# A change to a kernel

A Trainium2 kernel in raw Bass. Each change is traced through the code before it is run; then its result is given, and at the end why.

## The inputs

From the reference program:

~~~python
D_MODEL = 1024
BATCH = 1
SEQ = 1024
DEPTH = 1
DEC_BATCH = 8
DEC_SEQ = 1
PAST_LEN = 256
PAGE_SIZE = 128
N_HEADS = 8
HEAD_DIM = 64
V_DIM = 2 * HEAD_DIM
QK_WIDTH = N_HEADS * 2 * HEAD_DIM
ATTN_WIDTH = N_HEADS * V_DIM
ROPE_THETA = 10000.0
Q_BLOCK = 128
POOL_WINDOWS = (2, 4, 8, 16)
POOL_GROUPS = len(POOL_WINDOWS)
POOL_GROUP_DIM = 128
POOL_WIDTH = POOL_GROUPS * POOL_GROUP_DIM
POOL_OUT_DIM = D_MODEL // POOL_GROUPS
POOL_BUF = max(POOL_WINDOWS) - 1
N_BRANCHES = 2
IN_COLS = 2 * QK_WIDTH + ATTN_WIDTH + POOL_WIDTH + N_BRANCHES * D_MODEL
N_GROUPS = 4
EXPERTS_PER_GROUP = 4
N_EXPERTS = N_GROUPS * EXPERTS_PER_GROUP
TOP_K_IN_GROUP = 2
EXPERT_FF = D_MODEL // 4
LN_EPS = 1e-5
SUBLN_EPS = 1e-5
N_MOD = 6
kernel_name = "hybrid_pool_diffattn_hmoe_decode_step"
~~~

The reference program's inputs, by name, type and shape:

~~~text
x_prompt: float32 [1, 1024, 1024]
x_sample: float32 [8, 1, 1024]
cache_k: float32 [1, 20, 128, 8, 2, 64]
cache_v: float32 [1, 20, 128, 8, 128]
state_pool: float32 [1, 8, 15, 512]
page_table: int32 [8, 2]
c_prompt: float32 [1, 1024]
c_sample: float32 [8, 1024]
w_ada: float32 [1, 1024, 6144]
b_ada: float32 [1, 6144]
w_in: float32 [1, 1024, 5632]
lambda_q1: float32 [1, 64]
lambda_k1: float32 [1, 64]
lambda_q2: float32 [1, 64]
lambda_k2: float32 [1, 64]
subln_g: float32 [1, 128]
w_pool: float32 [1, 4, 128, 256]
pool_scale: float32 [1, 1024]
w_out: float32 [1, 1024, 1024]
ln1_g: float32 [1, 1024]
ln1_b: float32 [1, 1024]
w_group: float32 [1, 1024, 4]
b_group: float32 [1, 4]
w_router: float32 [1, 1024, 16]
b_router: float32 [1, 16]
w_e_gate: float32 [1, 16, 1024, 256]
w_e_up: float32 [1, 16, 1024, 256]
w_e_down: float32 [1, 16, 256, 1024]
ln2_g: float32 [1, 1024]
ln2_b: float32 [1, 1024]
~~~

## The kernel

This version passes the check below. Parts that the changes do not touch are left out, as marked.

~~~python
from contextlib import ExitStack
import numpy as np
import concourse.bass as bass
from concourse import mybir
F32 = mybir.dt.float32
F32R = mybir.dt.float32r
BF16 = mybir.dt.bfloat16
I32 = mybir.dt.int32
U32 = mybir.dt.uint32
ALU = mybir.AluOpType
ACT = mybir.ActivationFunctionType
AX = mybir.AxisListType
# ... lines 13 to 16 left out
NS = 8
# ... lines 18 to 81 left out
    def __init__(self, sem, per, first=0):
        self.sem, self.per, self.first = sem, per, first
    def wait(self, eng, h, k):
        eng.wait_ge(self.sem, h * self.per + (self.first + k + 1))
# ... lines 86 to 89 left out
        self.sem, self.last = sem, last
    def wait(self, eng, value):
        eng.wait_ge(self.sem, self.last + value)
class Chain:
    def __init__(self, eng, sem):
        self.eng, self.sem, self.base, self.n = eng, sem, 0, 0
# ... lines 96 to 118 left out
def _build(nc, ctx, I, O):
# ... lines 120 to 150 left out
    T0 = ctx.enter_context(nc.psum_tensor("T0", [P, 512], F32))
# ... lines 152 to 177 left out
    rstd1 = smp.take(1)
# ... lines 179 to 296 left out
    kout = f.take(SEQ, 8, P)
    vt32 = f.take(SEQ, 8, P)
    KV = f.take(16 * P, 16, P)
    q32, k32, v32 = f.take(T), f.take(T), f.take(T)
    assert f.at - 3 * T >= ada_one + KC * AW // 2 - KC * P
    swp = [f.take(PIECE) for _ in range(2)]
    wraw2 = [f.take(KC * P, KC, P) for _ in range(2)]
    wraw = wraw2
    assert f_pool <= f.at - 2 * KC * P and f.at - KC * P <= NF - 1344
    kvso = f.take(P)
    vso, kso = kvso[0:NS, :], kvso[32:32 + NS, :]
    ps32 = f.take(PAST + 2)
    os32 = ps32[:, 0:P]
    W8 = f.take(128, 16, 8)
    Bd = sqr[:, 0:1024].rearrange("p (b f) -> p b f", b=8)
    r2 = Pool_(R, NR)
    r2.at = r_heads
    qhl = [r2.take(SEQ) for _ in range(2)]
    khl = [r2.take(SEQ) for _ in range(2)]
    vhl = [r2.take(SEQ, 8, P) for _ in range(2)]
    wt = [[r2.take(512, 2, 256) for _ in range(2)] for _ in range(2)]
    def ev(name, per, first=0):
        return Event(sem(name), per, first)
    s_ready, smax, exp_done, comb = ev("s_ready", 8), ev("smax", 8), ev("exp_done", 8), ev("comb", 8)
    t_ready, wt_hi, wt_lo, pv_done = ev("t_ready", 10), ev("wt_hi", 10), ev("wt_lo", 10), ev("pv_done", 10)
    o_copied = ev("o_copied", 4)
    kt_ready, kt_copied = ev("kt_ready", 5), ev("kt_copied", 5)
    qk_hi, qk_lo, v_hi, v_lo = ev("qk_hi", 1), ev("qk_lo", 1), ev("v_hi", 1), ev("v_lo", 1)
    bd_done, qbc_ready, sT_done, sT_ready = ev("bd_done", 1), ev("qbc_ready", 1), ev("sT_done", 1), ev("sT_ready", 1)
    smx_done, sexp_done, pn_done = ev("smx_done", 1), ev("sexp_done", 1), ev("pn_done", 1)
    qbc_used = ev("qbc_used", 2)
    pnT_ready, w8_done, os_ready, os_copied = ev("pnT_ready", 1), ev("w8_done", 1), ev("os_ready", 1), ev("os_copied", 1)
    osT_ready, osT_copied = ev("osT_ready", 1), ev("osT_copied", 1)
    sq_done, ms_ready, ln_done, rst_done = ev("sq_done", 1), ev("ms_ready", 3), ev("ln_done", 3), ev("rst_done", 1)
    gate0_used = ev("gate0_used", 3)
    merged = ev("merged", 1)
    k_landed, v_landed = sem("kpages_landed"), sem("vpages_landed")
    poolc_landed = sem("poolc_landed")
    mg_st = sem("merged_stored")
    kout_st, vout_st, kvs_st = sem("kout_stored"), sem("vout_stored"), sem("kvs_stored")
    def at(a, n=D):
        return F[:, a:a + n]
    mt32 = [at(a).rearrange("p (k n) -> p k n", k=KC) for a in (0, 1024, 2064)]
    x3 = [at(3088), at(4112)]
    y3 = at(5136)
    x1t = [at(6160), at(17128)]
    g1b, l1g, l1b, sc2b, sh2b = at(7872), at(18160), at(16096), at(19192), at(20216)
# ... lines 344 to 349 stand in the diff
    wrgv = f.take(KC * 20, KC, 20)
    brg = f.take(20)
    rlv = f.take(180, 9, 20)
    wrg_wide = [F[:, 21240 + 20 * k:21240 + 20 * k + 32] for k in range(KC)]
    lane_sum, lane_sel = [at(7344 + P * i, P) for i in range(2)], at(7600, 20)
    lane_bank = [OB[:, 256 + P * i:256 + P * i + P] for i in range(2)]
    lanes_ready, lanes_copied = Again(pnT_ready.sem, H), Again(w8_done.sem, H)
    assert f.at <= NF - 18 * SLOT_TILES - P
    r3 = Pool_(R, NR)
    wo = [r3.take(KC * D, KC, D) for _ in range(2)]
    r3.at = 2 * KC * T
    mhl = [[r3.take(D, KC, P) for _ in range(2)] for _ in range(3)]
    WB = [AB[:, :], S[:, 0:1024], S[:, 1024:2048]]
    off3 = resum[:, 0:1]
    TABLES = 13
    def at3(n):
        t = NT if n == 0 else n - 1
        return t, NS if n == 0 else P
    wo_landed = [Again(ld_ada[i], 32 * ABUF.count(i)) for i in range(3)] + [Again(swap_landed[i], 64 * 3 * H) for i in range(2)]
    x3_landed, X3 = pool_st, 16 * 4
    off3_done, norm3_done = Again(comb.sem, 8 * H), Again(wt_hi.sem, 10 * H)
    mb_hi, mb_lo = Again(v_hi.sem, H), Again(bd_done.sem, H)
    wo_hi, wo_lo = sem("wo_hi"), sem("wo_lo")
    tab_landed = sem("tab_landed")
    m_landed = [Again(sem(f"m_landed{i}"), 0) for i in range(2)] + [Again(state_st, 16)]
    m_hi, m_lo = sem("m_hi"), sem("m_lo")
    wout_ready, wout_used = sem("wout_ready"), sem("wout_used")
    var_done, std_done = sem("var_done"), sem("std_done")
    h2_done = sem("h2_done")
    x1_st, h2_st = [sem(f"x1_st{i}") for i in range(2)], [sem(f"h2_st{i}") for i in range(2)]
    h2T_ready, h2T_copied, rl_ready = sem("h2T_ready"), sem("h2T_copied"), sem("rl_ready")
    x1_ready = sem("x1_ready")
    w12 = sb("w12", [P, 18], F32)
    w1c, w2c = w12[:, 0:9], w12[:, 9:18]
    slot = [sb(f"slot{i}", [P, 9], U32) for i in range(2)]
    idxs = sb("idxs", [P, SLOT_TILES], U32)
    wslot = sb("wslot", [P, SLOT_TILES], F32)
    ws_ready, ws_copied = sem("ws_ready"), sem("ws_copied")
    te = sb("te", [1, 32], I32)
    route_exp, route_exp_done = sem("route_exp"), sem("route_exp_done")
    m_mask, pos_ready, slots_done = sem("m_mask"), sem("pos_ready"), sem("slots_done")
    onehots, idx_ready = sem("onehots"), sem("idx_ready")
    f = Pool_(F, NF)
    M1, M2, M12, slotf = [f.take(144, 9, 16) for _ in range(4)]
    cnt = f.take(16)
    base = f.take(17)
    tef = f.take(32 * 16, 32, 16)
# ... lines 397 to 502 left out
    def _(sp):
        with nc.allow_non_contiguous_dma(reason="small tables by feature"):
# ... lines 505 to 599 left out
            def columns3(n):
                b, (t, rows) = n % 3, at3(n)
# ... lines 602 to 607 left out
            def rows3(n):
                t, rows = at3(n)
# ... lines 610 to 633 left out
            def last_tables():
# ... lines 635 to 637 left out
                table(l1b, I["ln1_b"].to_broadcast([P, D]))
                os_ready.wait(sp, H - 1, 0)
                table(g1s[0:NS, :], mod_d[1:9, 2 * D:3 * D])
                table(sc2s[0:NS, :], mod_d[1:9, 4 * D:5 * D])
# ... lines 642 to 644 left out
                for k, dst, src in ((5, l1g, I["ln1_g"]), (6, sc2b, mod_d[0:1, 4 * D:5 * D]), (7, sh2b, mod_d[0:1, 3 * D:4 * D])):
# ... lines 646 to 648 left out
                table(sh2s[0:NS, :], mod_d[1:9, 3 * D:4 * D])
# ... lines 650 to 693 left out
            sp.wait_ge(h2_done, 1)
# ... lines 695 to 703 left out
            for b in range(2):
                sp.wait_ge(x1_st[b], 16 * (5 if b == 0 else 4))
# ... lines 706 to 768 left out
    def _(pe):
# ... lines 770 to 998 left out
        def unit(n, k, halves=(0, 1)):
            rows = at3(n)[1]
# ... lines 1001 to 1108 left out
            unit(1, k)
        squares(H - 1)
        for k in range(5, 7):
            unit(1, k)
        for k in range(7):
            unit(2, k, (1,))
        unit(0, 7)
        for k in range(7):
            unit(2, k, (0,))
        for n in range(1, 3):
            unit(n, 7)
        def project(n, q, ks):
            b = n % 3
            if q == 0 and ks[0] == 0:
                pe.wait_ge(m_hi, n + 1)
                pe.wait_ge(m_lo, n + 1)
                pe.wait_ge(wout_used, n - 2)
            for k in ks:
                last = mm3(WB[b][:, 512 * q:512 * q + 512], [m[:, k, :] for m in mhl[b]],
                           [w[:, k, 512 * q:512 * q + 512] for w in wo], start=(k == 0), stop=(k == KC - 1))
            if q == 1 and ks[-1] == KC - 1:
                last.then_inc(wout_ready, 1)
        def turn_rows3(n, c, bank):
            rows = at3(n)[1]
            if c == 0:
                pe.wait_ge(h2_done, n + 1)
            if bank is T0:
                pe.wait_ge(h2T_copied, 2 * n + c)
            for k in range(4 * c, 4 * c + 4):
                last = tr(bank[:, (k % 4) * P:(k % 4) * P + rows], h2t[n % 2][0:rows, k * P:(k + 1) * P], ident[0:rows, 0:rows])
            last.then_inc(h2T_ready, 1)
        def router(n):
            rows = at3(n)[1]
            pe.wait_ge(h2T_copied, 2 * n + 2)
            if n >= 2:
                lanes_copied.wait(pe, n - 1)
            for r in range(2):
                for j in range(4):
                    last = mm(lane_bank[n % 2][32 * j:32 * j + 32, 0:rows], wrg_wide[4 * r + j], h2T[:, 4 * r + j, 0:rows],
                              start=(r == 0), stop=(r == 1), skip_group_check=True)
            last.then_inc(lanes_ready.sem, 1)
        def logits(n):
            t, rows = at3(n)
            lanes_copied.wait(pe, n + 1)
            mm(OB[0:rows, 20 * t:20 * t + 20], lane_sum[n % 2][:, 0:rows], lane_sel, start=True, stop=True, skip_group_check=True).then_inc(rl_ready, 1)
        ta, tb = (lambda n: turn_rows3(n, 0, T0)), (lambda n: turn_rows3(n, 1, T0))
        pe.wait_ge(tab_landed, 16 * TABLES)
        BETWEEN = {4: ((), (lambda: ta(0),), (), (lambda: tb(0),)),
                   5: ((lambda: router(0),), (lambda: ta(1), lambda: logits(0)), (lambda: tb(1),), (lambda: router(1),)),
                   6: ((lambda: ta(2), lambda: logits(1)), (lambda: tb(2),), (lambda: router(2),), (lambda: ta(3), lambda: logits(2))),
                   7: ((lambda: tb(3),), (lambda: router(3),), (lambda: logits(3),), (lambda: ta(4),)),
                   8: ((lambda: tb(4),), (lambda: router(4),), (lambda: ta(5), lambda: logits(4)), (lambda: tb(5),))}
        for n in range(3, 9):
            for e in range(4):
                project(n, e // 2, range(4 * (e % 2), 4 * (e % 2) + 4))
                for extra in BETWEEN.get(n, ((),) * 4)[e]:
                    extra()
        router(5)
        for n in (6, 7):
            ta(n)
            tb(n)
            logits(n - 1)
            router(n)
        pe.wait_ge(wout_used, 8)
        turn_rows3(8, 0, T0)
        turn_rows3(8, 1, Sb[0])
        logits(7)
        router(8)
        logits(8)
        pe.wait_ge(m_mask, 1)
        mm(TB[1][:, 0:160], onesb[:, :], Mb[:, :], start=True, stop=True)
        mm(T0[:, 0:160], trib[:, :], Mb[:, :], start=True, stop=True).then_inc(pos_ready, 1)
        for c in range(2):
            pe.wait_ge(onehots, c + 1)
            for t in range(NT + 1):
                n, rows = 9 * c + t, P if t < NT else NS
                last = mm(OB[:, 0:SLOT_TILES], row_hot[0:rows, n, :], tile_tok[0:rows, n, :], start=(n == 0), stop=(n == 17))
        last.then_inc(idx_ready, 1)
        stage_end(pe, 1)
        def turn_rows(n, b, landed, later):
            pe.wait_ge(xg_landed[b], landed)
            if later:
                pe.wait_ge(hg_lo, 2 * n)
            for k in range(KC):
                last = tr(TB[k // 4][:, (k % 4) * P:(k % 4 + 1) * P], xg[b][:, k * P:(k + 1) * P], ident)
                if k == 3:
                    last.then_inc(xgT_ready, 1)
            last.then_inc(xgT_ready, 1)
        def gate_up(n, b, later):
            pe.wait_ge(hg_hi, n * 2 + 2)
            pe.wait_ge(hg_lo, n * 2 + 2)
            if later:
                pe.wait_ge(av_done, n - 1)
            for q in range(2):
                pe.wait_ge(g_hi, n * 4 + (2 * q + 2))
                pe.wait_ge(g_lo, n * 2 + (q + 1))
                pe.wait_ge(u_lo, n * 2 + (q + 1))
                for k in range(4 * q, 4 * q + 4):
                    last = mm3(Sb[b], [x[:, k, :] for x in hg[b]], [w[:, k, :] for w in gu[b]], start=(k == 0), stop=(k == KC - 1))
            last.then_inc(gu_used, 1)
        def turn_act(n, later):
            pe.wait_ge(av_done, n + 1)
            if later:
                pe.wait_ge(avT_lo, n)
            for c in range(2):
                last = tr(PB[:, c * P:(c + 1) * P], av[:, c * P:(c + 1) * P], ident)
            last.then_inc(avT_ready, 1)
        def down(n, b, later):
# ... lines 1217 to 1227 left out
        def tile4(n, b, landed, before, more=True):
# ... lines 1229 to 1268 left out
    def _(act):
# ... lines 1270 to 1273 left out
        def act_(out, in_, func=ACT.Copy, **kw):
            return nc.scalar.activation(out, in_, func, **kw)
# ... lines 1276 to 1311 left out
        def pool_rows(g):
            for c in range(2):
# ... lines 1314 to 1316 left out
                for s in range(3):
                    n = 3 * ch + s
                    act.wait_ge(pool_ready, n + 1)
                    act_(poolo[c][:, s * PIECE:(s + 1) * PIECE], POOLBANK[n][:, 0:PIECE], ACT.Copy, scale=pscale[:, ch:ch + 1])\
# ... lines 1321 to 1335 left out
        def take(g):
# ... lines 1337 to 1351 left out
            elif n < 12:
# ... lines 1353 to 1360 left out
                act_(gate0[turn % 2] if h < H - 1 else q32[:, cols], bank, ACT.Tanh, scale=0.5).then_inc(piece_copied.sem, 1)
            else:
                act_((gate1 if h < H - 1 else k32)[:, cols], bank, ACT.Tanh, scale=0.5).then_inc(piece_copied.sem, 1)
# ... lines 1364 to 1382 left out
        def operands_qk(h):
# ... lines 1384 to 1386 left out
            act_(qhl[0], q32[:, 0:SEQ], ACT.Copy, scale=SCALE)
# ... lines 1388 to 1393 left out
        def exps(h, i):
# ... lines 1395 to 1398 left out
            act_(Pr[:, 0, 0:L], S[:, 0:L], ACT.Exp, bias=nmax[:, 0:1], accum_out=esum[:, 0:1])
            act_(Pr[:, 1, 0:L], S[:, SEQ:SEQ + L], ACT.Exp, bias=nmax[:, 1:2], accum_out=esum[:, 1:2]).then_inc(exp_done.sem, 1)
# ... lines 1401 to 1416 left out
        def inverse_rms(h):
            for c in range(3):
                ms_ready.wait(act, h, c)
                act_(sqr[:, c * PIECE:(c + 1) * PIECE], (SQBANK if h < H - 1 else SQLAST)[c][:, 0:PIECE], ACT.Ln, scale=1.0 / P, bias=const("eps")).then_inc(ln_done.sem, 1)
            ln_done.wait(act, h, 2)
            act_(sqr, sqr, ACT.Exp, scale=-0.5).then_inc(rst_done.sem, 1)
        def page_exps(h):
            smx_done.wait(act, h, 0)
            act_(ps32[0:16, 0:PAST + 1], TB[0][0:16, 0:PAST + 1], ACT.Exp, scale=SCALE, bias=snm[0:16, :], accum_out=sss[0:16, :]).then_inc(sexp_done.sem, 1)
# ... lines 1426 to 1438 left out
        def merged_hi(n):
            rows = at3(n)[1]
# ... lines 1441 to 1445 left out
        def last_hi(n):
            t, rows = at3(n)
# ... lines 1448 to 1535 left out
                    page_exps(h)
                    filler()
                    if h == H - 1:
                        merged_hi(0)
                        w_out_hi(1)
                        w_out_hi(2)
                if i == 6:
                    weights(h, 3)
                    exps(h, i)
                    filler()
                    weights(h, 4)
                    filler()
                    if h == H - 1:
                        w_out_hi(3)
                        w_out_hi(4)
                        merged_hi(1)
                if i == 7:
                    weights(h, 5)
                    if h < H - 1:
                        operands_qk(h + 1)
                    exps(h, i)
                    filler()
                    outputs(h, 2)
                    sample_rows(h)
                    filler()
                    if h == H - 1:
                        w_out_hi(5)
                    sample_columns(h)
        for n in range(6, 10):
            weights(H - 1, n)
            if n < 8:
                w_out_hi(n)
        outputs(H - 1, 3)
        squares(H - 1)
        merged_hi(2)
        inverse_rms(H - 1)
        merged.wait(act, H - 1, 0)
        for n in range(3):
            last_hi(n)
        def tile3(n):
            m_landed[n % 3].wait(act, 16 * (n // 3 + 1))
            act.wait_ge(wout_ready, n - 2)
            act_(mhl[n % 3][0], mt32[n % 3]).then_inc(m_hi, 1)
        def deviation(n):
            rows = at3(n)[1]
            act.wait_ge(var_done, n + 1)
            act_(rstd1[0:rows, :], mv[0:rows, 1:2], ACT.Sqrt, bias=const("eps")[0:rows, :]).then_inc(std_done, 1)
# ... lines 1583 to 1589 stand in the diff
            act.dma_start(x1_d[t * P:t * P + rows, :], x1t[n % 2][0:rows, :]).then_inc(x1_st[n % 2], 16)
        def h2_store(n):
            t, rows = at3(n)
            act.wait_ge(h2_done, n + 1)
            act.dma_start(h2_d[t * P:t * P + rows, :], h2t[n % 2][0:rows, :]).then_inc(h2_st[n % 2], 16)
        def columns(n, c, bank):
            rows = at3(n)[1]
            act.wait_ge(h2T_ready, 2 * n + c + 1)
            if n:
                lanes_ready.wait(act, n)
            act_(h2T[:, 4 * c:4 * c + 4, 0:rows], bank[:, :].rearrange("p (a b) -> p a b", a=4)[:, :, 0:rows]).then_inc(h2T_copied, 1)
        def lanes(n):
            rows = at3(n)[1]
            lanes_ready.wait(act, n + 1)
            if n >= 2:
                act.wait_ge(rl_ready, n - 1)
            act_(lane_sum[n % 2][:, 0:rows], lane_bank[n % 2][:, 0:rows]).then_inc(lanes_copied.sem, 1)
        def ca(n):
            if n:
                lanes(n - 1)
            columns(n, 0, T0)
        def cb(n):
            columns(n, 1, T0)
        tile3(3)
        deviation(0)
        normal(0)
        tile3(4)
        x1_store(0)
        deviation(1)
        normal(1)
        tile3(5)
        h2_store(0)
        x1_store(1)
        ca(0)
        deviation(2)
        normal(2)
        tile3(6)
        cb(0)
        h2_store(1)
        x1_store(2)
        ca(1)
        deviation(3)
        normal(3)
        tile3(7)
        cb(1)
        h2_store(2)
        x1_store(3)
        ca(2)
        deviation(4)
        normal(4)
        tile3(8)
        cb(2)
        h2_store(3)
        x1_store(4)
        ca(3)
        cb(3)
        deviation(5)
        normal(5)
        h2_store(4)
        x1_store(5)
        ca(4)
        deviation(6)
        normal(6)
        h2_store(5)
        cb(4)
        x1_store(6)
        ca(5)
        deviation(7)
        normal(7)
        cb(5)
        h2_store(6)
        ca(6)
        cb(6)
        x1_store(7)
        deviation(8)
        normal(8)
        h2_store(7)
        ca(7)
        cb(7)
        h2_store(8)
        ca(8)
        columns(8, 1, Sb[0])
        lanes(8)
        x1_store(8)
        act.wait_ge(route_exp, 1)
        act_(rt36[0], rt36[1], ACT.Exp).then_inc(route_exp_done, 1)
        act.wait_ge(route_exp, 2)
        act_(r9[2], r9[3], ACT.Exp).then_inc(route_exp_done, 1)
        act.wait_ge(route_exp_done, 2)
        act.wait_ge(h2T_copied, 18)
        def gate_up_hi(n, b, landed):
            act.wait_ge(e_landed[b], landed)
            for q in range(2):
                k = slice(4 * q, 4 * q + 4)
                act_(gu[b][0][:, k, 0:FF], raw_g[b][:, k, :]).then_inc(g_hi, 1)
                act_(gu[b][0][:, k, FF:2 * FF], raw_u[b][:, k, :]).then_inc(g_hi, 1)
        def silu4(n, b, later):
            act.wait_ge(gu_used, n + 1)
            if later:
                act.wait_ge(av_done, n)
            act_(silu, Sb[b][:, 0:FF], ACT.Silu).then_inc(silu_ok, 1)
        def rows_out(n, b, i, st):
            act.wait_ge(dn_used, n + 1)
            if st is not None:
                act.wait_ge(y_st[b], st)
            act_(yv[b], S[:, 1024:2048], ACT.Copy, scale=wslot[:, bass.ds(i + b * HALF, 1)] if not isinstance(i, int) else wslot[:, i + b * HALF:i + b * HALF + 1]).then_inc(y_copied, 1)
            act.wait_ge(y_copied, n + 1)
            act.dma_start(y_d[bass.ds((i + b * HALF) * P, P), :], yv[b]).then_inc(y_st[b], 16)
        def act_hi(n, later):
            act.wait_ge(avT_ready, n + 1)
            if later:
                act.wait_ge(dn_used, n)
            act_(aT[0], PB[:, 0:FF].rearrange("p (a b) -> p a b", a=2)).then_inc(avT_hi, 1)
        def rows_hi(n, b):
            for q in range(2):
                act.wait_ge(xgT_ready, n * 2 + (q + 1))
                act_(hg[b][0][:, 4 * q:4 * q + 4, :], TB[q][:, :].rearrange("p (a b) -> p a b", a=4)).then_inc(hg_hi, 1)
        def down_hi(n, b, landed, later):
            act.wait_ge(d_landed[b], landed)
            if later:
                act.wait_ge(dn_used, n - 1)
            for c in range(2):
                act_(dn[b][0][:, c, :], raw_d[b][:, c, :]).then_inc(dn_hi, 1)
        def tile4(n, b, i, before, more=True):
            if more:
                rows_hi(n + 1, 1 - b)
            if before >= 1:
                act_hi(n - 1, before >= 2)
            if before >= 2:
# ... lines 1719 to 1741 left out
        def total(t):
            rows = P if t < NT else NS
            sum5.wait(act, t + 1)
            act_(x5[t][0:rows, :], WB[t % 3][0:rows, :], ACT.Identity, accum_out=total5[t % 3][0:rows, :]).then_inc(total_done.sem, 1)
        def squared(t):
            rows = P if t < NT else NS
            mean_done.wait(act, t + 1)
            act_(WB[t % 3][0:rows, :], WB[t % 3][0:rows, :], ACT.Square, bias=nmean5[t % 3][0:rows, :], accum_out=square5[t % 3][0:rows, :]).then_inc(square_done.sem, 1)
            square_done.wait(act, t + 1)
            act_(rstd5[t % 3][0:rows, :], square5[t % 3][0:rows, :], ACT.Sqrt, scale=1.0 / D, bias=const("eps")[0:rows, :]).then_inc(std5.sem, 1)
# ... lines 1752 to 1758 left out
    def _(dve):
        V = Chain(dve, v_chain)
        TT, TS, STT = nc.vector.tensor_tensor, nc.vector.tensor_scalar, nc.vector.scalar_tensor_tensor
# ... lines 1762 to 1764 left out
        def mark(ins, semaphore, value):
            ins.then_inc(semaphore, 1)
            dve.wait_ge(semaphore, value)
        def rsum(out, in_):
            return nc.vector.tensor_reduce(out, in_, AX.X, ALU.add)
# ... lines 1770 to 1778 left out
        def h_part(m):
# ... lines 1780 to 1782 left out
            mark(TS(h32[m % 2], TB[m % 2][:, :], modT[:, 8 + m // 2, 0:1], modT[:, m // 2, 0:1], ALU.mult, ALU.add), h_full, m + 1)
        def ada_sum(n, bank):
            dve.wait_ge(ada_done, n + 1)
            for j in range(LANES):
                cols = slice(LW * j, LW * j + LW)
                last = TT(modrow[ABUF[n]][0:9, cols], bank[32 * j:32 * j + 9, 0:LW], badab[ABUF[n]][0:9, cols], ALU.add)
            mark(last, ada_row, n + 1)
        def mod_columns(n):
            c = CHUNK[n]
            dve.wait_ge(modT_done, n + 1)
            mark(TS(modT[:, 2 * c:2 * c + 2, :], OB[:, 0:18].rearrange("p (a b) -> p a b", a=2), 1.0 if c >= 4 else 0.0, None, ALU.add),
# ... lines 1794 to 1804 left out
        mark(rsum(lamt[:, 2:4], lamv[:, 0:2, :]), lam_sum, 1)
# ... lines 1806 to 1810 left out
        mark(TT(hs32, hs32, modT[:, 0:8, 1:9], ALU.add), hs_ready, 1)
# ... lines 1812 to 1815 left out
        V(TT(coef, coef, const("coef_a"), ALU.add))
# ... lines 1817 to 1826 left out
        mark(nc.vector.tensor_copy(stall, TB[0][:, 0:480].rearrange("p (g n) -> p g n", g=4)), stT_copied, 1)
        def pooled_rows(g, win):
# ... lines 1829 to 1831 left out
            for l in range(g + 1):
                w, dst = 1 << l, (sA, sB)[l % 2]
                V(TT(dst[:, 16:16 + SEQ], cur[:, 16:16 + SEQ], cur[:, 16 - w:16 - w + SEQ], ALU.add))
# ... lines 1835 to 1839 left out
            V(TT(ssum, ssum, us, ALU.add))
            mark(STT(out=pooled[:, SEQ:T], in0=ssum, scalar=1.0 / win, in1=us, op0=ALU.mult, op1=ALU.subtract), pooled_done, g + 1)
            dve.wait_ge(pl_hi, 2 * g + 1)
            mark(TT(wpr[1], wp32[:, g, :], wpr[0].bitcast(F32), ALU.subtract), pool_split, 2 * g + 1)
            dve.wait_ge(pl_hi, 2 * g + 2)
            mark(TT(plr[1], pooled, plr[0].bitcast(F32), ALU.subtract), pool_split, 2 * g + 2)
        for g, win in enumerate(WIN):
            pooled_rows(g, win)
        def rope(g):
# ... lines 1849 to 1855 left out
            TT(rows, rows, other, ALU.add).then_inc(piece_rope.sem, 1)
# ... lines 1857 to 1882 left out
        def combine(h, i):
# ... lines 1884 to 1896 left out
            STT(out=w, in0=Pr[:, 1, 0:L], scalar=resum[:, 1:2], in1=w, op0=ALU.mult, op1=ALU.add).then_inc(comb.sem, 1)
# ... lines 1898 to 1910 left out
                V(rsum(sT[:, j, :].rearrange("p (b m) -> p b m", m=2),
                       KV.rearrange("p (b j) (m d) -> p b j m d", j=2, m=2)[:, :, j]))
            V(TT(qs, qs, ks, ALU.mult))
            TT(sE, qs.rearrange("p (b o) -> p b o", o=1).to_broadcast([P, 8, 2]),
               const("half").rearrange("p (o m) -> p o m", o=1).to_broadcast([P, 8, 2]), ALU.mult).then_inc(sT_done.sem, 1)
        def page_max(h):
            sT_ready.wait(dve, h, 0)
            V(rmax(snm[0:16, :], TB[0][0:16, 0:PAST + 1]))
            TS(snm[0:16, :], snm[0:16, :], -SCALE, None, ALU.mult).then_inc(smx_done.sem, 1)
        def page_weights(h):
            sexp_done.wait(dve, h, 0)
            V(nc.vector.reciprocal(srs[0:16, :], sss[0:16, :]))
            V(TT(srs[0:16, :], srs[0:16, :], coef[0:16, :], ALU.mult))
            TS(ps32[0:16, 0:PAST + 1], ps32[0:16, 0:PAST + 1], srs[0:16, :], None, ALU.mult).then_inc(pn_done.sem, 1)
        def page_columns(h):
            pnT_ready.wait(dve, h, 0)
            V(rsum(wsum.rearrange("p j b -> p (j b)"), TB[0][:, 0:32].rearrange("p (n m) -> p n m", m=2)))
            V(TT(W8.rearrange("p (b j) c -> p b j c", j=2),
                 const("delta").rearrange("p (b o c) -> p b o c", b=8, o=1).to_broadcast([P, 8, 2, 8]),
                 wsum.rearrange("p j (b o) -> p b j o", o=1).to_broadcast([P, 8, 2, 8]), ALU.mult))
            TS(dgw[0:NS, :], ident[0:NS, 0:NS], TB[0][0:NS, 32:33], None, ALU.mult).then_inc(w8_done.sem, 1)
        def pool_gate(h, k):
            turn = 3 * h + k
            copied(dve, 9 + 15 * h + (k if h == H - 1 else 9 + k))
            if k == 0:
                dve.wait_ge(poolc_landed, (h + 1) * 16)
            cols = slice(k * PIECE, (k + 1) * PIECE)
            STT(out=poolc[:, cols], in0=gate0[turn % 2] if h < H - 1 else q32[:, cols], scalar=1.0, in1=poolc[:, cols], op0=ALU.add, op1=ALU.mult).then_inc(gate0_used.sem, 1)
        def merge(h):
            copied(dve, 9 + 15 * h + (5 if h == H - 1 else 14))
            osT_copied.wait(dve, h, 0)
            sq_done.wait(dve, h, 0)
            V(STT(out=O32, in0=gate1 if h < H - 1 else k32, scalar=1.0, in1=O32, op0=ALU.add, op1=ALU.mult))
            if h == H - 1:
                tables3()
            rst_done.wait(dve, h, 0)
            V(STT(out=O32, in0=sqr, scalar=sublng, in1=O32, op0=ALU.mult, op1=ALU.mult))
            gate0_used.wait(dve, h, 2)
            TT(poolc, poolc, O32, ALU.add).then_inc(merged.sem, 1)
        def tables3():
            chunk_split(dve, N_CHUNKS - 1)
            V(nc.vector.memset(rlv, 0.0))
            V(nc.vector.memset(Mb[:, :], 0.0))
            V(nc.vector.memset(segs, 1.0))
            V(nc.vector.memset(segs.rearrange("p (e j) -> p e j", e=16)[:, :, 0:1], 0.0))
            dve.wait_ge(tab_landed, 16 * TABLES)
            V(TT(lane_sel, ident[:, 0:20], ident[:, 32:52], ALU.add))
# ... lines 1958 to 1963 stand in the diff
            TT(wo[1][:, k, :], wo32[k % 5], wo[0][:, k, :].bitcast(F32), ALU.subtract).then_inc(wo_lo, 1)
        def merged_lo(n):
            b, rows, heads = n % 3, at3(n)[1], 7 if n < 3 else 8
            dve.wait_ge(m_hi, n + 1)
            TT(mhl[b][1][:, 0:heads, 0:rows], mt32[b][:, 0:heads, 0:rows], mhl[b][0][:, 0:heads, 0:rows].bitcast(F32), ALU.subtract)\
                .then_inc(m_lo, 1)
        def last_lo(n):
            t, rows = at3(n)
            mb_hi.wait(dve, n + 1)
            TT(mhl[n][1][:, 7, 0:rows], poolc[:, t * P:t * P + rows], mhl[n][0][:, 7, 0:rows].bitcast(F32), ALU.subtract).then_inc(mb_lo.sem, 1)
        def ropes(h, i):
            for g in step_pieces(h, i):
                if kind(g)[1] < 6:
                    rope(g)
        def chunk_lo(h, i):
            for g in step_pieces(h, i):
                c = g // 3 + 2
                if g % 3 == 2 and c < N_CHUNKS:
                    if c == 5:
                        dve.wait_ge(w_lo.sem, U_CHUNKS + 5)
                    dve.wait_ge(w_landed[c % 2], raw_landed(c))
                    dve.wait_ge(w_hi.sem, U_CHUNKS + c + 1)
                    TT(whl[c % 2][1], wraw2[c % 2], whl[c % 2][0].bitcast(F32), ALU.subtract).then_inc(w_lo.sem, 1)
        for g in range(6):
            rope(g)
        operands_qk(0)
        for h in range(H):
            for i in range(8):
                if i == 7:
                    page_columns(h)
                maxima(h, i)
                if i:
                    chunk_lo(h, i - 1)
                elif h:
                    chunk_lo(h - 1, 7)
                if i == 0:
                    combine(h, i)
                    if h:
                        weights(h - 1, 6)
                        weights(h - 1, 7)
                if i == 1:
                    if h:
                        weights(h - 1, 8)
                    sample_queries(h)
                    ropes(h, 0)
                    combine(h, i)
# ... lines 2010 to 2018 left out
                    combine(h, i)
                    ropes(h, 2)
                    if h:
                        merge(h - 1)
                if i == 4:
                    weights(h, 1)
                    combine(h, i)
                    weights(h, 2)
                    page_scores(h)
                    if h == H - 1:
                        w_out_lo(0)
                if i == 5:
                    page_max(h)
                    combine(h, i)
                    page_weights(h)
                    pool_gate(h, 0)
                    if h == H - 1:
                        merged_lo(0)
                        w_out_lo(1)
                        w_out_lo(2)
                if i == 6:
                    weights(h, 3)
                    weights(h, 4)
                    combine(h, i)
                    pool_gate(h, 1)
                    if h == H - 1:
                        w_out_lo(3)
                        w_out_lo(4)
                        merged_lo(1)
                if i == 7:
                    weights(h, 5)
                    if h < H - 1:
                        operands_qk(h + 1)
                    combine(h, i)
                    pool_gate(h, 2)
                    if h == H - 1:
                        w_out_lo(5)
        for n in range(6, 10):
            weights(H - 1, n)
            if n < 8:
                w_out_lo(n)
        merged_lo(2)
        merge(H - 1)
        for n in range(3):
            last_lo(n)
        def sums3(n):
            b, rows = n % 2, at3(n)[1]
            y = y3[0:rows, :]
            dve.wait_ge(wout_ready, n + 1)
            mark(STT(out=y, in0=(g1b if n else g1s)[0:rows, :], scalar=1.0, in1=WB[n % 3][0:rows, :], op0=ALU.add, op1=ALU.mult), wout_used, n + 1)
            if n < 6:
                merged_lo(n + 3)
            dve.wait_ge(x3_landed[b], X3 + 16 * (n // 2 + 1))
            V(STT(out=y, in0=x3[b][0:rows, :], scalar=ALPHA, in1=y, op0=ALU.mult, op1=ALU.add))
            for q in range(2):
                V(nc.vector.bn_stats(stat[0:rows, q, :], y[:, 512 * q:512 * q + 512]))
            mark(nc.vector.bn_aggr(mv[0:rows, :], stat[0:rows, :, :].rearrange("p a b -> p (a b)")), var_done, n + 1)
        def offset3(n):
            rows = at3(n)[1]
# ... lines 2078 to 2110 stand in the diff
        V(TT(rlv[:, 0:NT, :], OB[:, 0:20 * NT].rearrange("p (t n) -> p t n", t=NT),
             brg.rearrange("p (o n) -> p o n", o=1).to_broadcast([P, NT, 20]), ALU.add))
        V(TT(rlv[0:NS, NT, :], OB[0:NS, 20 * NT:20 * NT + 20], brg[0:NS, :], ALU.add))
        def bc(a, n):
            return a.rearrange("p (t o) -> p t o", o=1).to_broadcast([P, 9, n])
        dec = const("dec").rearrange("p (o n) -> p o n", o=1).to_broadcast([P, 9, 4])
        def first_max(values, m, scratch, hot):
            V(rmax(m, values))
            V(TT(scratch, values, bc(m, 4), ALU.is_equal))
            V(TT(scratch, scratch, dec, ALU.mult))
            V(rmax(r9[1], scratch))
            V(TT(hot, scratch, bc(r9[1], 4), ALU.is_equal))
        gl = rlv[:, :, 0:4]
        first_max(gl, r9[0], rt36[0], oh_g)
        mark(TT(rt36[1], gl, bc(r9[0], 4), ALU.subtract), route_exp, 1)
        hg44 = oh_g.rearrange("p t (g o) -> p t g o", o=1).to_broadcast([P, 9, 4, 4])
        M14 = M1.rearrange("p t (g e) -> p t g e", g=4)
        M24 = M2.rearrange("p t (g e) -> p t g e", g=4)
        V(TT(M14, rlv[:, :, 4:20].rearrange("p t (g e) -> p t g e", g=4), hg44, ALU.mult))
        V(rsum(esel, M1.rearrange("p t (g e) -> p t e g", g=4)))
        first_max(esel, r9[2], oh2, oh1)
        V(STT(out=esel, in0=oh1, scalar=-BIG, in1=esel, op0=ALU.mult, op1=ALU.add))
        first_max(esel, r9[3], slotf[:, :, 0:4], oh2)
        mark(TT(r9[3], r9[3], r9[2], ALU.subtract), route_exp, 2)
        for M, oh in ((M14, oh1), (M24, oh2)):
            V(TT(M, hg44, oh.rearrange("p t (o e) -> p t o e", o=1).to_broadcast([P, 9, 4, 4]), ALU.mult))
        V(TT(M12, M1, M2, ALU.add))
        mark(TT(Mb[:, :].rearrange("p (e j) -> p j e", e=16)[:, 1:10, :], M12, bc(const("valid"), 16), ALU.mult), m_mask, 1)
        V(nc.vector.memset(base[:, 0:1], 0.0))
        dve.wait_ge(pos_ready, 1)
        scan = nc.vector.tensor_tensor_scan
        V(scan(pref, segs, TB[1][:, 0:160], 0.0, ALU.mult, ALU.add))
        by_expert = pref.rearrange("p (e j) -> p e j", e=16)
        V(TS(cnti[:, :], by_expert[:, :, 9:10].rearrange("p e o -> p (e o)"), float(P - 1), float(P), ALU.add, ALU.max))
        V(TS(cnti[:, :], cnti[:, :], 7, 7, ALU.arith_shift_right, ALU.logical_shift_left))
        V(nc.vector.tensor_copy(cnt, cnti[:, :]))
        V(scan(base[:, 1:NE + 1], cnt, cnt, 0.0, ALU.add, ALU.max))
        V(TT(slotf, T0[:, 0:160].rearrange("p (e j) -> p j e", e=16)[:, 1:10, :], pref.rearrange("p (e j) -> p j e", e=16)[:, 0:9, :], ALU.add))
        V(TT(slotf, slotf, base[:, 0:16].rearrange("p (o e) -> p o e", o=1).to_broadcast([P, 9, 16]), ALU.add))
        V(TT(M1, M1, slotf, ALU.mult))
        V(TT(M2, M2, slotf, ALU.mult))
        V(rsum(slot2[:, 0, :], M1))
        V(rsum(slot2[:, 1, :], M2))
        V(nc.vector.tensor_copy(sloti[:, :], slot2.rearrange("p c t -> p (c t)")))
        V(TS(sloti[:, :], sloti[:, :], P - 1, None, ALU.bitwise_and))
        V(nc.vector.tensor_copy(slotr.rearrange("p c t -> p (c t)"), sloti[:, :]))
        V(TT(slotb, slot2, slotr, ALU.subtract))
# ... lines 2158 to 2161 left out
        for c in range(2):
# ... lines 2163 to 2165 left out
            mark(TT(tile_tok[:, half, :], tile_hot[:, half, :].bitcast(F32), tokens, ALU.mult), onehots, c + 1)
        dve.wait_ge(route_exp_done, 2)
        V(rsum(r9[0], rt36[0]))
        V(TS(r9[3], r9[2], 1.0, None, ALU.add))
# ... lines 2170 to 2174 left out
        mark(nc.vector.tensor_copy(idxs[:, :], OB[:, 0:SLOT_TILES]), slots_done, 1)
# ... lines 2176 to 2206 left out
        def tile4(n, b, before, more=True):
# ... lines 2208 to 2217 left out
        mark(nc.vector.tensor_copy(wslot[:, :], PB[:, 0:SLOT_TILES]), ws_copied, 1)
# ... lines 2219 to 2230 left out
        V(TS(g2b, g2b, 1.0, None, ALU.add))
        def gated5(t):
# ... lines 2233 to 2235 left out
            if t < 4:
                V(TT(y, y, yb[t], ALU.add))
            if t == NT:
                dve.wait_ge(tab5, 64)
                V(TS(g2s[0:NS, :], g2s[0:NS, :], 1.0, None, ALU.add))
# ... lines 2241 to 2245 left out
        def centred5(t):
# ... lines 2247 to 2249 left out
            V(STT(out=x, in0=x, scalar=nmean5[t % 3][0:rows, :], in1=l2g[0:rows, :], op0=ALU.add, op1=ALU.mult))
        def affine5(t):
# ... lines 2252 to 2255 left out
            STT(out=ya[t][0:rows, :], in0=x, scalar=r, in1=l2b[0:rows, :], op0=ALU.mult, op1=ALU.add).then_inc(out_ready.sem, 1)
# ... lines 2257 to 2265 left out
    def _(pool):
# ... lines 2267 to 2278 left out
        def late(n):
# ... lines 2280 to 2282 left out
            nc.gpsimd.tensor_tensor(modrow[b][0:9, 0:AW], modrow[b][0:9, 0:AW], badab[b][0:9, 0:AW], ALU.add).then_inc(ada_row, 1)
# ... lines 2284 to 2325 left out
        for t in range(4, NT + 1):
            y5_landed[t].wait(pool, 16)
            gather5(t, 1, ya[t], compute_op=ALU.add)
# ... lines 2329 to 2340 left out
def kernel(**inputs):
# ... lines 2342 to 2346 left out
    for name in INS + ["cst", "rope"]:
        a = np.ascontiguousarray(cst if name == "cst" else rope if name == "rope" else inputs[name])
        arrays[f"in_{name}"] = a
        ins[name] = nc.dram_tensor(f"in_{name}", a.shape, mybir.dt.from_np(a.dtype), kind="ExternalInput").ap()
# ... lines 2351 to 2354 left out
~~~

## The check

Each version is built for the chip and then run in the instruction-level simulator with its race detector on. The run must end, and the outputs must be finite and agree with the reference within bounds. A version can fail by a data race, a semaphore race, a deadlock, NaN or inf, wrong values, a read of memory that it has not written, or a refusal by the build. The simulator fills memory that was never written with NaN and refuses most reads of bytes that still belong to an earlier tile. The race detector takes semaphore waits and drains, with what follows from them, as order. Queue order serves between TensorE's matmuls and transposes, except in the row-tile case below; on another engine it does not order a compute instruction's write after an earlier compute instruction's read, whatever the distance. It also counts as data races, when nothing orders them, two engines on one PSUM bank and 32-partition quadrant, reads included; two matmuls from different row tiles of one tiling mode into one bank and quadrant; and two Pool instructions in which different Q7 cores both read or both write the same 16 partitions, the cores being counted from each operand's start partition. A wait on an engine's compute instruction covers its earlier compute instructions. Most reads of SBUF or PSUM bytes last written under another tensor's name are refused, padding included.

## Change 1, to the kernel above

~~~diff
--- before.py
+++ after.py
@@ -344,6 +344,7 @@
     h2t = [at(8904), at(9936)]
     h2T = at(10968).rearrange("p (k n) -> p k n", k=KC)
     sc2s, g1s, sh2s = at(14048), at(15072), at(12000)
+    b2b = h2t[1]
     wo32 = [at(a) for a in (18160, 19192, 20216, 12000, 13024)]
     f = Pool_(F, NF)
     f.at = 21240
@@ -1583,7 +1584,9 @@
         def normal(n):
             rows = at3(n)[1]
             off3_done.wait(act, n + 1)
-            act_(y3[0:rows, :], y3[0:rows, :], ACT.Identity, scale=rstd1[0:rows, :], bias=off3[0:rows, :]).then_inc(norm3_done.sem, 1)
+            if n >= 2:
+                act.wait_ge(x1_st[n % 2], 16 * (n // 2))
+            act_(x1t[n % 2][0:rows, :], y3[0:rows, :], ACT.Identity, scale=rstd1[0:rows, :], bias=off3[0:rows, :]).then_inc(norm3_done.sem, 1)
         def x1_store(n):
             t, rows = at3(n)
             act.wait_ge(x1_ready, n + 1)
@@ -1958,6 +1961,9 @@
             for j in range(2, 4):
                 V(TT(lane_sel, lane_sel, ident[:, 32 * j:32 * j + 20], ALU.add))
             V(TS(sc2b, sc2b, 1.0, None, ALU.add))
+            V(TT(b2b, l1b, sc2b, ALU.mult))
+            V(TT(sh2b, b2b, sh2b, ALU.add))
+            V(TT(sc2b, l1g, sc2b, ALU.mult))
             V(TS(sc2s[0:NS, :], sc2s[0:NS, :], 1.0, None, ALU.add))
         def w_out_lo(k):
             dve.wait_ge(wo_hi, k + 1)
@@ -2078,33 +2084,43 @@
             dve.wait_ge(std_done, n + 1)
             V(nc.vector.reciprocal(rstd1[0:rows, :], rstd1[0:rows, :]))
             STT(out=off3[0:rows, :], in0=mv[0:rows, 0:1], scalar=-1.0, in1=rstd1[0:rows, :], op0=ALU.mult, op1=ALU.mult).then_inc(off3_done.sem, 1)
-        def affine3(n):
-            b, rows = n % 2, at3(n)[1]
-            x = x1t[b][0:rows, :]
-            norm3_done.wait(dve, n + 1)
-            if n >= 2:
-                dve.wait_ge(x1_st[b], 16 * (n // 2))
-            V(TT(x, y3[0:rows, :], l1g[0:rows, :], ALU.mult))
-            mark(TT(x, x, l1b[0:rows, :], ALU.add), x1_ready, n + 1)
-        def scaled3(n):
-            b, rows = n % 2, at3(n)[1]
+        def free3(n):
+            b = n % 2
             if n == 0:
                 dve.wait_ge(mg_st, 16 * H)
             if n >= 2:
                 dve.wait_ge(h2_st[b], 16 * (n // 2))
                 dve.wait_ge(h2T_ready, 2 * n - 2)
-            V(TT(h2t[b][0:rows, :], x1t[b][0:rows, :], (sc2b if n else sc2s)[0:rows, :], ALU.mult))
+        def hidden3(n):
+            b = n % 2
+            norm3_done.wait(dve, n + 1)
+            free3(n)
+            V(TT(h2t[b], x1t[b], sc2b, ALU.mult))
+            mark(TT(h2t[b], h2t[b], sh2b, ALU.add), h2_done, n + 1)
+        def scaled3(n):
+            b, rows = n % 2, at3(n)[1]
+            norm3_done.wait(dve, n + 1)
+            V(TT(x1t[b][0:rows, :], x1t[b][0:rows, :], l1g[0:rows, :], ALU.mult))
         def shifted3(n):
             b, rows = n % 2, at3(n)[1]
-            mark(TT(h2t[b][0:rows, :], h2t[b][0:rows, :], (sh2b if n else sh2s)[0:rows, :], ALU.add), h2_done, n + 1)
-        for n in range(9):
+            mark(TT(x1t[b][0:rows, :], x1t[b][0:rows, :], l1b[0:rows, :], ALU.add), x1_ready, n + 1)
+        def samples3():
+            free3(0)
+            V(TT(h2t[0][0:NS, :], x1t[0][0:NS, :], sc2s[0:NS, :], ALU.mult))
+            mark(TT(h2t[0][0:NS, :], h2t[0][0:NS, :], sh2s[0:NS, :], ALU.add), h2_done, 1)
+        sums3(0)
+        offset3(0)
+        scaled3(0)
+        shifted3(0)
+        samples3()
+        for n in range(1, 9):
             sums3(n)
-            if n:
+            if n >= 2:
                 scaled3(n - 1)
             offset3(n)
-            if n:
+            if n >= 2:
                 shifted3(n - 1)
-            affine3(n)
+            hidden3(n)
         scaled3(8)
         shifted3(8)
         dve.wait_ge(rl_ready, 9)
~~~

### Trace

1. The diff, hunk by hunk.
- Buffers: `b2b = h2t[1]` is a second name for F columns 9936..10960.
- `normal(n)` on ScalarE: the destination changes from `y3` to `x1t[n % 2]`, with a new wait on `x1_st[n % 2]` for n >= 2.
- `tables3` on VectorE: three new `TT` lines. They write `b2b`, `sh2b` and `sc2b`, and read `l1b`, `l1g`, `sc2b`, `b2b` and `sh2b`.
- The VectorE norm loop: `affine3` is removed. `free3`, `hidden3` and `samples3` are added, and `scaled3`/`shifted3` now make x1 instead of h2. `h2_done` now comes from `hidden3(n)` for n >= 1 and from `samples3()` for n = 0, and `x1_ready` from `shifted3(n)`, which runs one iteration later for n >= 1.
- The ScalarE call list (`tile3(3)`, `deviation(0)`, ...) is in no hunk.

2. Legality and algebra. The new operands are fp32 SBUF tiles on VectorE and ScalarE. With z the normalised row, h2 was (z·l1g + l1b)·(1+sc2) + sh2. The new tables give sc2b = l1g(1+sc2) and sh2b = l1b(1+sc2) + sh2, so z·sc2b + sh2b is the same value. For n = 0 the sample rows use `sc2s`/`sh2s` on finished x1, which is also right. The sources are covered by `dve.wait_ge(tab_landed, 16 * TABLES)` ahead of these lines, and each `V(...)` chains to the next. The algebra closes.

3. Is `b2b` free inside `tables3`? `tables3` runs within `merge(H - 1)`, between the first `STT` on `O32` and the reads of `sqr`, `poolc` and `O32`. The old first writes to `h2t` came after `dve.wait_ge(mg_st, 16 * H)`, much later.
The addresses suggest a neighbourhood: kout, vt32 and KV line up with 12000, 13024 and 14048, and q32 and k32 with 16096 and 17128. The steps 8904, 9936 and 10968 are 1032 = T apart, the width of `O32`, `sqr` and `poolc`. If 9936 is one of those, the write damages a live operand, or races with ScalarE's `sqr` writes before `rst_done`. The lines that place them (152 to 296) are left out, so this stays a possibility and not a finding.

4. The write to `x1t` on ScalarE. For n = 2, `normal(2)` waits `x1_st[0] >= 16`, which is store 0. Store 0 follows `x1_ready >= 1`, marked by `shifted3(0)`, after `scaled3(0)` and before `samples3()`. `samples3()` still reads `x1t[0]` after that mark. However, `off3_done` 3 is incremented after `samples3()`, whose final `mark` is waited on VectorE, and `normal(2)` waits on it. So that read is ordered. For n = 8 the wait is 64, stores 0, 2, 4 and 6, which is the right count.

5. `y3` reuse. `sums3(n+1)` rewrites `y3` after ScalarE read it in `normal(n)`. `hidden3(n)` has `norm3_done.wait(dve, n + 1)` before that, and for n = 0 `scaled3(0)` has it. Closed.

6. `h2t` reuse. `free3(n)` keeps the `h2_st` and `h2T_ready` waits. For n = 2 they need `h2_st[0] >= 16` and `h2T_ready >= 2`; for n = 8, 64 and 14. For n = 1 `mg_st` has already been waited by `samples3()`. The counts agree with the old ones. `hidden3(2)` now needs store 0 and both transposes of tile 0. `h2_store(0)` is before `normal(2)` in the ScalarE list, so that much is issued. The second transposed half uses T0 after `columns(0, 0, T0)`, which `ca(0)` performs before `deviation(2)`.

7. Can the moved `x1_ready` be met where ScalarE waits for it? Tile 0: the list is `deviation(0)`, `normal(0)`, `tile3(4)`, `x1_store(0)`. VectorE runs `offset3(0)`, `scaled3(0)`, `shifted3(0)`, which mark `x1_ready` 1. `x1_store(0)` waits `act.wait_ge(x1_ready, n + 1)` = 1 and passes.
Tile 1: ScalarE goes on with `deviation(1)`, `normal(1)`, `tile3(5)`, `h2_store(0)`, `x1_store(1)`, `ca(0)`, `deviation(2)`. VectorE runs `sums3(1)`, `offset3(1)`, `hidden3(1)`, so `h2_done` is 2 while `x1_ready` is still 1. `x1_store(1)` therefore waits for 2 at this point.

8. Who brings `x1_ready` to 2? Only `shifted3(1)`, called in the trip n = 2 of the loop. That trip is `sums3(2)`, `scaled3(1)`, `offset3(2)`, `shifted3(1)`, `hidden3(2)`.
`sums3(2)` waits `wout_ready >= 3` and marks `var_done` 3. Its operands for tile 2 do not depend on `x1_store(1)`: `mhl[2]` was prepared before the loop. `scaled3(1)` passes on `norm3_done` 2. Then `offset3(2)` holds `dve.wait_ge(std_done, n + 1)`, that is 3.
`std_done` 3 comes only from `deviation(2)`. In the ScalarE list `deviation(2)` stands after `x1_store(1)`.

9. The cycle. ScalarE is at `x1_store(1)`, needing `x1_ready` 2. VectorE is at `offset3(2)`, needing `std_done` 3. ScalarE's `deviation(2)` is behind the first wait, and VectorE's `shifted3(1)` is behind the second. Can ScalarE step past the wait? The Trainium skill states that ScalarE and VectorE queues are strict FIFO, and each engine has its own instruction stream, so neither can take its later instruction first.
Does another engine increment either semaphore? `x1_ready` is printed only in the `mark` of `shifted3`, and `std_done` only in `deviation`.
In the version before, `affine3(1)` marked `x1_ready` 2 in the trip n = 1, ahead of `offset3(2)`. That is why the same ScalarE list ran. The hang does not depend on timing.

10. Later trips would have the same shape: `x1_store(2)` stands before `deviation(3)`, yet `x1_ready` 3 now follows `offset3(3)`. The fault belongs to the pairing of the new VectorE order with the unchanged ScalarE list.

11. Weighing. The cycle of steps 7 to 9 holds on every schedule and stops the run at tile 1 or 2, before any output can be compared. The early scratch of step 3 could be met earlier: as a race if those columns are `sqr`, or as wrong values, which the hang would hide, if they are `O32` or `poolc`. It rests on left-out lines. The forecast is a deadlock between `x1_store(1)` on ScalarE and `offset3(2)` on VectorE.

Verdict before the run: it deadlocks (chance of passing: 2 in 100).

### Result

The version deadlocked.

~~~text
DeadlockException: Deadlock detected!
simulate(): machine quiescent with 16 timeline(s) still parked — deadlock:
  Core 0: DVE waits for ACT, ACT waits for DVE.
  The program has branches, so an instruction said to be still to come may never run.
  Core 0: DVE is stuck at I-14436 (Reciprocal, kernel.py:2085): std_done (Sem205) is 2 and must be >= 3. ACT I-11805 (Activation, kernel.py:1276) would add 1, but comes 2 instructions after I-11801, where ACT is stuck; 6 more instructions would add to it.
  Core 0: ACT is stuck at I-11801 (DMACopy, kernel.py:1593): x1_ready (Sem214) is 1 and must be >= 2. DVE I-14439 (TensorTensor, kernel.py:2106) would add 1, but comes 2 instructions after I-14436, where DVE is stuck; 7 more instructio
~~~

## Trying a fix

Steps 7 to 9: DVE at `offset3(2)` needs `std_done` 3 while ACT at `x1_store(1)` needs `x1_ready` 2. Marking `x1_ready` before `offset3(n)` opens every trip, stores unmoved. `b2b`, step 3's likely second fault, moves behind `samples3()`, where `mg_st` was waited.

~~~diff
--- before.py
+++ after.py
@@ -1962,7 +1962,4 @@
                 V(TT(lane_sel, lane_sel, ident[:, 32 * j:32 * j + 20], ALU.add))
             V(TS(sc2b, sc2b, 1.0, None, ALU.add))
-            V(TT(b2b, l1b, sc2b, ALU.mult))
-            V(TT(sh2b, b2b, sh2b, ALU.add))
-            V(TT(sc2b, l1g, sc2b, ALU.mult))
             V(TS(sc2s[0:NS, :], sc2s[0:NS, :], 1.0, None, ALU.add))
         def w_out_lo(k):
@@ -2114,11 +2111,13 @@
         shifted3(0)
         samples3()
+        V(TT(b2b, l1b, sc2b, ALU.mult))
+        V(TT(sh2b, b2b, sh2b, ALU.add))
+        V(TT(sc2b, l1g, sc2b, ALU.mult))
         for n in range(1, 9):
             sums3(n)
             if n >= 2:
                 scaled3(n - 1)
+                shifted3(n - 1)
             offset3(n)
-            if n >= 2:
-                shifted3(n - 1)
             hidden3(n)
         scaled3(8)
~~~

`x1_store(n)` now needs only `sums3(n + 1)`, and the `tile3` calls and transposes behind that precede the store in ScalarE's list, so no cycle remains through tile 8. The combined tables are finished before `hidden3(1)` reads them. The remaining risk lies in left-out SP loads: `h2_done` 9 now precedes the last reads of `l1g` and `l1b`, and a load that frees those columns on it would race. A pass is likelier. Chance of passing: 77 in 100.

The patched version passed the check.

The run confirms that the moved mark cures the cycle; the patched version was not run on a chip. It gives up the room for `shifted3(n - 1)` to overlap `normal(n)`. "`x1_store(n)` now needs only `sums3(n + 1)`" is false: `scaled3(n)` and `shifted3(n)` also come first, and stores 0 and 8 wait for no later sums. The `b2b` move rests on a guess at left-out lines, and no run tested it alone.

## Why change 1 failed

The deciding rule is in the code, with the Trainium skill's statement that ScalarE and VectorE queues are strict FIFO: two engines hang when each waits for an increment queued behind the other's wait. Before the change, `affine3(n)` marked `x1_ready` in its own trip, ahead of the next `offset3`, which protected the ScalarE order. Neither wait depends on timing, so a chip would hang too (not run).

The trace in hindsight. Steps 7 to 9 decided it: they name the two waits, their values and the instructions behind them. Step 10's later trips agree with the code; the failing run stopped before them.

Step 3 rested on left-out lines and on a guess about addresses. The deadlock leaves it unsettled. The patched version no longer has that exposure: it drops the `b2b` write from `tables3` and makes it just after `samples3()`, behind the `last_lo` calls and the `mg_st` wait. Whether the early write did harm was not run.

To carry over. When a producer's mark moves later on one engine, check the instruction order of the engine that waits for it: each wait on that mark must stand after every instruction of the waiting engine on which the moved mark now depends, directly or through other engines.
